# A change to a kernel

A Trainium2 kernel in Tile. Each change is traced through the code before it is run; then its result is given, and at the end why.

## The inputs

From the reference program:

~~~python
D_MODEL = 1024
BATCH = 1
SEQ = 1024
DEPTH = 1
HEAD_DIM = 64
ATTN_Q_HEADS = D_MODEL // (2 * HEAD_DIM)
ATTN_KV_HEADS = ATTN_Q_HEADS // 4
ATTN_GROUP = ATTN_Q_HEADS // ATTN_KV_HEADS
ATTN_WIDTH = ATTN_Q_HEADS * HEAD_DIM
KV_WIDTH = ATTN_KV_HEADS * HEAD_DIM
WINDOW = 128
BLOCK = 128
ROPE_THETA = 500000.0
ROT_DIM = HEAD_DIM // 4
RWKV_HEADS = D_MODEL // (2 * HEAD_DIM)
RWKV_WIDTH = RWKV_HEADS * HEAD_DIM
DECAY_RANK = 64
ICLR_RANK = 64
GATE_RANK = 128
N_BRANCH = 2
D_FF = 4 * D_MODEL
PLE_DIM = 256
NORM_EPS = 1e-6
GN_EPS = 64e-5
O_Q = 0
O_K = O_Q + ATTN_WIDTH
O_V = O_K + KV_WIDTH
O_RWKV = O_V + KV_WIDTH
RWKV_COLS = 3 * RWKV_WIDTH + DECAY_RANK + ICLR_RANK + GATE_RANK
O_GATE = O_RWKV + RWKV_COLS
IN_COLS = O_GATE + N_BRANCH * D_MODEL
kernel_name = 'hybrid_swa_rwkv7_encoder'
_drawn_inputs = setup_inputs
def setup_inputs(seed: int = 0) -> dict:
    key = jax.random.key(seed)
    ks = jax.random.split(key, 32)
    f32 = jnp.float32
    L = DEPTH
    def nrm(k, shape, scale):
        return jax.random.normal(k, shape, f32) * scale
    def gain(k, shape):
        return 1.0 + 0.05 * jax.random.normal(k, shape, f32)
    return {
        'x': nrm(ks[0], (BATCH, SEQ, D_MODEL), 1.0),
        'p': nrm(ks[1], (DEPTH, BATCH, SEQ, PLE_DIM), 1.0),
        'norm_mix': gain(ks[2], (L, D_MODEL)),
        'w_in': nrm(ks[3], (L, D_MODEL, IN_COLS), D_MODEL ** -0.5),
        'shift_mu': jax.random.uniform(ks[4], (L, RWKV_COLS), f32),
        'q_norm': gain(ks[5], (L, HEAD_DIM)),
        'k_norm': gain(ks[6], (L, HEAD_DIM)),
        'sink': nrm(ks[7], (L, ATTN_Q_HEADS), 0.5),
        'w0': jax.random.uniform(ks[8], (L, 2, RWKV_WIDTH), f32, minval=-6.0, maxval=1.0),
        'w2': nrm(ks[9], (L, 2, DECAY_RANK, RWKV_WIDTH), 0.1),
        'a0': nrm(ks[10], (L, 2, RWKV_WIDTH), 0.5),
        'a2': nrm(ks[11], (L, 2, ICLR_RANK, RWKV_WIDTH), ICLR_RANK ** -0.5),
        'g2': nrm(ks[12], (L, GATE_RANK, RWKV_WIDTH), GATE_RANK ** -0.5),
        'k_k': 0.85 + 0.05 * jax.random.normal(ks[13], (L, RWKV_WIDTH), f32),
        'k_a': gain(ks[14], (L, RWKV_WIDTH)),
        'r_k': nrm(ks[15], (L, 2, RWKV_HEADS, HEAD_DIM), 0.1),
        'lnx_w': gain(ks[16], (L, RWKV_WIDTH)),
        'lnx_b': nrm(ks[17], (L, RWKV_WIDTH), 0.02),
        'w_up_attn': nrm(ks[18], (L, ATTN_WIDTH, D_MODEL), ATTN_WIDTH ** -0.5),
        'w_up_rwkv': nrm(ks[19], (L, RWKV_WIDTH, D_MODEL), RWKV_WIDTH ** -0.5),
        'w_out': nrm(ks[20], (L, D_MODEL, D_MODEL), D_MODEL ** -0.5),
        'norm_ffn': gain(ks[21], (L, D_MODEL)),
        'w_ff1': nrm(ks[22], (L, D_MODEL, D_FF), D_MODEL ** -0.5),
        'w_ff2': nrm(ks[23], (L, D_FF, D_MODEL), D_FF ** -0.5),
        'norm_ple': gain(ks[24], (L, D_MODEL)),
        'w_ple_gate': nrm(ks[25], (L, D_MODEL, D_MODEL), D_MODEL ** -0.5),
        'w_ple': nrm(ks[26], (L, PLE_DIM, D_MODEL), PLE_DIM ** -0.5),
    }
def setup_inputs(seed=0):
    import zlib
    import numpy as np
    out = dict(_drawn_inputs(seed))
    spreads = {}
    factors = {'q_norm': 8.0,
     'k_norm': 8.0,
     'sink': 8.0,
     'w2': 4.656,
     'k_k': 3.871,
     'k_a': 3.558,
     'lnx_w': 3.877,
     'lnx_b': 8.0,
     'norm_ple': 26.988}
    for name, (base, spread) in spreads.items():
        noise = np.random.default_rng([zlib.crc32(name.encode()), seed]).standard_normal(out[name].shape)
        drawn = base * np.exp(spread * noise) if base else spread * noise
        out[name] = __import__('jax').numpy.asarray(drawn.astype(out[name].dtype))
    for name, factor in factors.items():
        out[name] = (out[name] * factor).astype(out[name].dtype)
    return out
~~~

## The kernel

This version passes the check below. Parts that the changes do not touch are left out, as marked.

~~~python
from contextlib import ExitStack
import numpy as np
import concourse.bass as bass
import concourse.tile as tile
from concourse import mybir
from concourse._compat import with_exitstack
F32 = mybir.dt.float32
F32R = mybir.dt.float32r
AF = mybir.ActivationFunctionType
ALU = mybir.AluOpType
AX = mybir.AxisListType
PSUM = bass.MemoryType.PSUM
DRAM = bass.MemoryType.DRAM
P = 128
T = 1024
DM = 1024
NT = T // P
KT = DM // P
C = 64
NCH = T // C
NP = 4
NH = 8
ND = 2
FF = 4096
PLE = 256
O_RWKV = 768
O_GATE = 2560
EPS = 1e-6
LOW = 1000000
X1AT = 5
FILL = (96, 6, 6, 8, 10, 10, 10)
GN_EPS = 64e-5
W_SCALE = -0.5 * float(np.exp(np.float64(-0.5)))
PC = {}
# ... lines 35 to 38 left out
NPC = _n
def shape_constants():
    i = np.arange(P)
    one = np.zeros((P, P), np.float32)
    one[(i[:, None] // 64) == (i[None, :] // 64)] = 1.0
    gm = np.zeros((P, ND, P), np.float32)
    s = i[:, None] % 64
    t = i[None, :] % 64
    strict = i[None, :] < 64
    gm[:, 0] = np.where(strict, s < t, s <= t)
    gm[:, 1] = np.where(strict, s > t, s >= t)
    band = np.zeros((P, 3, P), np.float32)
    band[:, 0] = np.where(i[None, :] >= i[:, None], 0.0, -1e30)
    band[:, 2] = np.where(i[None, :] <= i[:, None], 0.0, -1e30)
    inv = np.power(np.float32(500000.0), -np.arange(8, dtype=np.float32) * np.float32(2.0) / np.float32(16))
    ang = np.arange(T, dtype=np.float32)[:, None] * inv[None, :].astype(np.float32)
    cs = np.stack([np.cos(ang), np.sin(ang)], 1).astype(np.float32)
    cs = cs.reshape(NT, P, 2, 8).transpose(1, 0, 2, 3)
    scan = np.ones((P, NCH, C), np.float32)
    scan[:, :, 0] = 0.0
    c = {
        "ident": np.eye(P, dtype=np.float32),
        "one": one,
        "gmask": gm,
# ... lines 63 to 67 left out
def lay_out(inputs):
# ... lines 69 to 81 left out
    out["qkn"] = np.ascontiguousarray(np.concatenate([np.tile(a["q_norm"], 8), np.tile(a["k_norm"], 2), a["sink"]])[None])
# ... lines 83 to 89 left out
def block_kernel(ctx: ExitStack, tc: tile.TileContext, I: dict, out: bass.AP, dbg=None):
    nc = tc.nc
    dbg = dbg or {}
    def dump(name, src):
        if name in dbg:
            nc.sync.dma_start(dbg[name], src)
    def pool(stack, name, bufs=1, **kw):
        return stack.enter_context(tc.tile_pool(name=name, bufs=bufs, reuse_waits="tile", **kw))
    G = pool(ctx, "glob")
    DR = pool(ctx, "dram", space=DRAM)
    def const(name, shape):
        t_ = G.tile(shape, F32, name=name)
        nc.sync.dma_start(t_, I[name])
        return t_
    ra_d = DR.tile([ND, NCH, P, NP, P], F32, name="ra_d")
    bk_d = DR.tile([ND, NCH, P, NP, P], F32, name="bk_d")
    v_d = DR.tile([T, NH * 64], F32, name="v_d")
    sg_d = DR.tile([P, T], F32, name="sg_d")
    bv_d = DR.tile([NP, P, T], F32, name="bv_d")
    at_d = DR.tile([P, NP, T], F32, name="at_d")
    g_d = DR.tile([2 * KT, P, T], F32, name="g_d")
    mg_d = DR.tile([KT, P, T], F32, name="mg_d")
    kT_d = DR.tile([P, 2, 2, T], F32R, name="kT_d")
    qT_d = DR.tile([NT, P, NH, P], F32R, name="qT_d")
    va_d = DR.tile([T, P], F32, name="va_d")
    neghalf = G.tile([P, 1], F32, name="neghalf")
    nc.vector.memset(neghalf, -0.5)
    def rstd_of(pl, ss, n, width, eps):
        ms = pl.tile([P, width], F32, name="ms", tag="rs_ms")
        nc.vector.tensor_scalar(out=ms, in0=ss, scalar1=1.0 / n, scalar2=eps, op0=ALU.mult, op1=ALU.add)
        r = pl.tile([P, width], F32, name="rstd", tag="rs_r")
        nc.gpsimd.tensor_tensor(out=r, in0=ms, in1=neghalf.broadcast_to([P, width]), op=ALU.pow)
        return r
    def split(hi, lo, src, lo_eng=None):
        nc.scalar.copy(hi, src)
        (lo_eng or nc.vector).tensor_tensor(out=lo, in0=src, in1=hi.bitcast(F32), op=ALU.subtract)
    def load_w(pl, tag, src, n, bufs=2, sbufs=2, lo_eng=None, stag=None, parts=1):
        k = src.shape[1]
        hi = pl.tile([P, k, n], F32R, name="whi", tag=tag + "_hi", bufs=bufs)
        lo = pl.tile([P, k, n], F32R, name="wlo", tag=tag + "_lo", bufs=bufs)
        step = k // parts
        for i in range(0, k, step):
            st = pl.tile([P, step, n], F32, name="wst", tag=stag or tag + "_st", bufs=sbufs)
            nc.sync.dma_start(st, src[:, i:i + step])
            split(hi[:, i:i + step], lo[:, i:i + step], st, lo_eng or nc.gpsimd)
        return hi, lo
    def mm3_steps(ps, pairs):
        n = len(pairs)
        for i, (ah, al, bh, bl) in enumerate(pairs):
            nc.tensor.matmul(ps, ah, bh, start=(i == 0), stop=False)
            yield
            nc.tensor.matmul(ps, ah, bl, start=False, stop=False)
            yield
            nc.tensor.matmul(ps, al, bh, start=False, stop=(i == n - 1))
            if i < n - 1:
                yield
    def mm3(ps, pairs):
        n = len(pairs)
        for i, (ah, al, bh, bl) in enumerate(pairs):
            nc.tensor.matmul(ps, ah, bh, start=(i == 0), stop=False)
            nc.tensor.matmul(ps, ah, bl, start=False, stop=False)
            nc.tensor.matmul(ps, al, bh, start=False, stop=(i == n - 1))
    def norm_tile(pl, xt, gain, t):
        xs = pl.tile([P, DM], F32, name="xs", tag="nt_xs")
        ss = pl.tile([P, 1], F32, name="ss", tag="nt_ss")
        nc.scalar.activation(out=xs, in_=xt, func=AF.Square, accum_out=ss)
        r = rstd_of(pl, ss, DM, 1, EPS)
        nc.vector.scalar_tensor_tensor(out=xs, in0=xt, scalar=r, in1=gain, op0=ALU.mult, op1=ALU.mult)
        return xs
    def transpose_steps(pp, tag, xs, hi_of, lo_of, nk=KT):
        for q in range(0, nk, 4):
            w = min(4, nk - q)
            tp = pp.tile([P, 4, P], F32, name="tp", tag=tag, bufs=2)
            for j in range(w):
                nc.tensor.transpose(tp[:, j, :], xs[:, (q + j) * P:(q + j + 1) * P], ident)
            split(hi_of(q, w), lo_of(q, w), tp[:, 0:w, :])
            yield
    def transpose_split(*a, **kw):
        for _ in transpose_steps(*a, **kw):
            pass
    sY, sH1, sH0, sW, sQ, sMM = (ExitStack() for _ in range(6))
    PY = pool(sY, "y", side="right")
    PH1 = pool(sH1, "hT1", side="right")
    PH0 = pool(sH0, "hT0")
    Hh, Hl = [None, None], [None, None]
    for i, ph in ((1, PH1), (0, PH0)):
        Hh[i] = ph.tile([P, KT, 512], F32R, name=f"hh{i}")
        Hl[i] = ph.tile([P, KT, 512], F32R, name=f"hl{i}")
    w_in = I["w_in"].rearrange("(k p) n -> p k n", p=P)
    def proj(c0):
        hi, lo = load_w(PW, "w", w_in[:, :, c0:c0 + P], P, parts=2)
        res = []
        for h in range(2):
            ps = PMM.tile([P, 512], F32, name="mm", tag="mm", bufs=3)
            mm3(ps, [(hi[:, k, :], lo[:, k, :], Hh[h][:, k, :], Hl[h][:, k, :]) for k in range(KT)])
            res.append(ps)
        return res
    def gates(h, pp, **kw):
        for m in range(2 * KT):
            c0 = O_GATE + m * P
            hi, lo = load_w(PWG, "gw", w_in[:, :, c0:c0 + P], P, sbufs=3, parts=2)
            ps = pp.tile([P, 512], F32, name="gmm", **kw)
            yield from mm3_steps(ps, [(hi[:, k, :], lo[:, k, :], Hh[h][:, k, :], Hl[h][:, k, :]) for k in range(KT)])
            th = PWG.tile([P, 512], F32, name="gth", bufs=2)
            nc.scalar.activation(out=th, in_=ps, func=AF.Tanh, scale=0.5)
            nc.sync.dma_start(g_d[m, :, 512 * h:512 * h + 512], th)
            yield
    QW = pool(sQ, "wqkv")
    PMM = pool(sMM, "psA", space=PSUM)
    with ExitStack() as s0:
        A0 = pool(s0, "x0", bufs=2)
        PT0 = pool(s0, "ps0", space=PSUM)
        xts, wq = [], []
        def load_x(t, eng):
            xt = A0.tile([P, DM], F32, name="xt", tag="xt", bufs=4)
            eng.dma_start(xt, I["x"][t * P:(t + 1) * P, :])
            xts.append(xt)
        def load_wq(k, eng):
            st = QW.tile([P, 768], F32, name="wqs", bufs=3)
            eng.dma_start(st, w_in[:, k, 0:768])
            hi = QW.tile([P, 768], F32R, name=f"wqh{k}")
            lo = QW.tile([P, 768], F32R, name=f"wql{k}")
            split(hi, lo, st, nc.vector)
            wq.append((hi, lo))
        load_x(0, nc.sync)
        ident = const("ident", [P, P])
        gain = A0.tile([P, DM], F32, name="gain", bufs=1)
        nc.scalar.dma_start(gain, I["gains"][0:1, :].partition_broadcast(P))
        def normed(t):
            xs = norm_tile(A0, xts[t], gain, t)
            h, tq = divmod(t, 4)
            tsl = slice(tq * P, (tq + 1) * P)
            return transpose_steps(
                PT0, "tp0", xs,
                lambda q, w: Hh[h][:, q:q + w, tsl],
                lambda q, w: Hl[h][:, q:q + w, tsl],
            )
        for _ in normed(0):
            pass
        for k in range(KT):
            load_wq(k, nc.sync)
            if k == X1AT:
                load_x(1, nc.sync)
        cs = QW.tile([P, NT, 2, 8], F32, name="cs")
        nc.sync.dma_start(cs, I["cs"])
        qkn = QW.tile([P, 648], F32, name="qkn")
        nc.sync.dma_start(qkn, I["qkn"].partition_broadcast(P))
        for t in range(2, NT):
            load_x(t, nc.sync)
        gqk = qkn[:, 0:640].rearrange("p (h d) -> p h d", d=64)
        NQK = NH + 2
        parts = []
        def heads(t):
            q2, k4 = parts[t]
            qkT = QW.tile([P, NH + 4, P], F32R, name="qkT", bufs=1)
            for q in range(3):
                tp = PT0.tile([P, 4, P], F32, name="qtp", tag="tp0", bufs=2)
                for j in range(4):
                    src = q2[:, 4 * q + j, :, :] if q < 2 else k4[:, j // 2, j % 2, :, :]
                    nc.tensor.transpose(tp[:, j, :], src.bitcast(F32), ident)
                nc.scalar.copy(qkT[:, 4 * q:4 * q + 4, :], tp)
                yield
            nc.gpsimd.dma_start(qT_d[t], qkT[:, 0:NH, :])
            nc.gpsimd.dma_start(kT_d[:, :, :, t * P:(t + 1) * P], qkT[:, NH:NH + 4, :].rearrange("p (a b) t -> p a b t", a=2))
        for t in range(NT):
            tps = normed(t + 1) if t + 1 < NT else iter(())
            hps = heads(t - 2) if t > 1 else iter(())
            order = {0: tps, 1: hps, 3: tps, 4: hps, 6: hps}
            h, tq = divmod(t, 4)
            tsl = slice(tq * P, (tq + 1) * P)
            qkv = QW.tile([P, 768], F32, name="qkv", bufs=2)
            pss = [PT0.tile([P, 384], F32, name="psq", bufs=3) for _ in range(2)]
            for k in range(KT):
                ah, al = Hh[h][:, k, tsl], Hl[h][:, k, tsl]
                for g in range(2):
                    gs = slice(384 * g, 384 * g + 384)
                    nc.tensor.matmul(pss[g], ah, wq[k][0][:, gs], start=(k == 0), stop=False)
                    nc.tensor.matmul(pss[g], ah, wq[k][1][:, gs], start=False, stop=False)
                    nc.tensor.matmul(pss[g], al, wq[k][0][:, gs], start=False, stop=(k == KT - 1))
                next(order.get(k, iter(())), None)
            for it in (tps, hps):
                for _ in it:
                    pass
            for g in range(2):
                nc.scalar.copy(qkv[:, 384 * g:384 * g + 384], pss[g])
            nc.sync.dma_start(va_d[t * P:(t + 1) * P, :], qkv[:, 640:768])
            qk = qkv[:, 0:640].rearrange("p (h d) -> p h d", d=64)
            qn = QW.tile([P, NQK, 64], F32, name="qn", bufs=1)
            nc.scalar.activation(out=qn, in_=qk, func=AF.Square)
            ss = QW.tile([P, NQK], F32, name="ss2", bufs=1)
            nc.vector.tensor_reduce(out=ss, in_=qn, axis=AX.X, op=ALU.add)
            nc.vector.tensor_scalar(out=ss, in0=ss, scalar1=1.0 / 64, scalar2=EPS, op0=ALU.mult, op1=ALU.add)
            r = QW.tile([P, NQK], F32, name="r2", bufs=1)
            nc.gpsimd.tensor_tensor(out=r, in0=ss, in1=neghalf.broadcast_to([P, NQK]), op=ALU.pow)
            qn = QW.tile([P, NQK, 64], F32, name="qn", bufs=1)
# ... lines 285 to 289 left out
            u = [QW.tile([P, NQK, 8], F32, name=f"u{i}", bufs=1) for i in range(4)]
# ... lines 291 to 296 left out
            q2 = QW.tile([P, NH, 2, 64], F32R, name="q2", bufs=3)
            nc.scalar.copy(q2[:, :, 0, :], qn[:, 0:NH])
            nc.vector.tensor_tensor(out=q2[:, :, 1, :], in0=qn[:, 0:NH], in1=q2[:, :, 0, :].bitcast(F32), op=ALU.subtract)
            k4 = QW.tile([P, 2, 2, 2, 64], F32R, name="k4", bufs=3)
            kt = qn[:, NH:NH + 2]
            for j in range(2):
                nc.scalar.copy(k4[:, :, 0, j, :], kt)
                nc.vector.tensor_tensor(out=k4[:, :, 1, j, :], in0=kt, in1=k4[:, :, 0, 0, :].bitcast(F32), op=ALU.subtract)
            parts.append((q2, k4))
        for t in (NT - 2, NT - 1):
            for _ in heads(t):
                pass
    sQ.close()
    PW = pool(sW, "wA", side="right")
    kT = PY.tile([P, 2, 2, T], F32R, name="kT", tag="yk")
    nc.gpsimd.dma_start(kT, kT_d)
    one = const("one", [P, P])
    gmask = const("gmask", [P, ND, P])
    pc = G.tile([P, NPC], F32, name="pc")
    nc.sync.dma_start(pc, I["pc"])
    one64 = G.tile([P, P], F32, name="one64")
    nc.vector.tensor_scalar_mul(one64, one, 1.0 / 64)
    Dt = G.tile([P, ND, NP, NCH], F32, name="Dt")
    def col(name, j):
        return pc[:, PC[name] + j:PC[name] + j + 1]
    with ExitStack() as s1:
        A1 = pool(s1, "prep")
        PX = pool(s1, "psx", space=PSUM)
        omm = A1.tile([P, 14], F32, name="omm")
        hmu = A1.tile([P, 14], F32, name="hmu")
# ... lines 327 to 329 left out
        hb = A1.tile([P, 16], F32, name="hb")
        w00 = PC["w0"]
        nc.vector.tensor_scalar_mul(hb, pc[:, w00:w00 + 16], 0.5)
        hka = A1.tile([P, 4], F32, name="hka")
        oka = A1.tile([P, 4], F32, name="oka")
        nc.vector.tensor_scalar_mul(hka, pc[:, PC["k_a"]:PC["k_a"] + 4], 0.5)
        nc.vector.tensor_scalar(out=oka, in0=hka, scalar1=-1.0, scalar2=1.0, op0=ALU.mult, op1=ALU.add)
        wa2 = A1.tile([P, ND, 512], F32, name="wa2")
        nc.sync.dma_start(wa2, I["wa2"])
        scan = A1.tile([P, T], F32, name="scan")
        nc.sync.dma_start(scan, I["scan"])
        def shifted(c0, mi):
            pss = proj(c0)
            zr = A1.tile([P, T + 2], F32, name="zr", bufs=2)
            nc.vector.memset(zr[:, 0:1], 0.0)
            nc.vector.memset(zr[:, T + 1:T + 2], 0.0)
            zc = z = A1.tile([P, T], F32, name="z", bufs=4)
            for h in range(2):
                nc.scalar.copy(zr[:, 1 + 512 * h:513 + 512 * h], pss[h])
                nc.scalar.activation(out=zc[:, 512 * h:512 * h + 512], in_=pss[h], func=AF.Copy, scale=omm[:, mi:mi + 1])
            sm = A1.tile([P, T], F32, name="sm", bufs=1)
            nc.gpsimd.tensor_tensor(out=sm, in0=zr[:, 0:T], in1=zr[:, 2:T + 2], op=ALU.add)
            nc.vector.scalar_tensor_tensor(out=z, in0=sm, scalar=hmu[:, mi:mi + 1], in1=zc, op0=ALU.mult, op1=ALU.add)
            return z
        wl = A1.tile([P, T], F32, name="wl")
        z = shifted(O_RWKV + 1536, 12)
        dump("z12", z)
        nc.scalar.activation(out=wl[0:64, :], in_=z[0:64, :], func=AF.Tanh)
        nc.scalar.copy(wl[64:128, :], z[64:128, :])
        z = shifted(O_RWKV + 1664, 13)
        sg = A1.tile([P, T], F32, name="sg", tag="th", bufs=2)
        nc.scalar.activation(out=sg, in_=z, func=AF.Tanh, scale=0.5)
# ... lines 362 to 364 left out
        def lora(d, p, rows, bias_col):
            th = A1.tile([P, T], F32, name="th", bufs=2)
            for h in range(2):
                ps = PX.tile([P, 512], F32, name="px", tag="px", bufs=3)
                nc.tensor.matmul(ps, wa2[rows, d, p * P:(p + 1) * P], wl[rows, 512 * h:512 * h + 512], start=True, stop=True)
                nc.scalar.activation(out=th[:, 512 * h:512 * h + 512], in_=ps, func=AF.Tanh, scale=0.5, bias=hb[:, bias_col:bias_col + 1])
            return th
        def add_bonus(p, rk, vz):
            bv = A1.tile([P, T], F32, name="bv", tag="vt", bufs=1)
            for h in range(2):
                hs = slice(512 * h, 512 * h + 512)
                ps = PX.tile([P, 512], F32, name="px", tag="px", bufs=3)
                nc.tensor.matmul(ps, one, rk[:, hs], start=True, stop=True)
                nc.vector.tensor_tensor(out=bv[:, hs], in0=ps, in1=vz[:, hs], op=ALU.mult)
            nc.sync.dma_start(bv_d[p], bv)
        bonus = None
        for p in range(NP):
            kz = shifted(O_RWKV + 512 + p * P, 4 + p)
            rz = shifted(O_RWKV + p * P, p)
            if bonus:
                add_bonus(*bonus)
            vz = shifted(O_RWKV + 1024 + p * P, 8 + p)
            kk = A1.tile([P, T], F32, name="kk", bufs=1)
            ri = A1.tile([P, T], F32, name="ri", tag="sm", bufs=1)
            sq = A1.tile([P, T], F32, name="sq", tag="th", bufs=2)
            nc.scalar.activation(out=sq, in_=kz, func=AF.Square, scale=col("k_k", p))
            for h in range(2):
                hs = slice(512 * h, 512 * h + 512)
                ps = PX.tile([P, 512], F32, name="px", tag="px", bufs=3)
# ... lines 394 to 400 left out
            for d in range(ND):
                th = lora(d, p, slice(0, 64), d * NP + p)
                nc.vector.tensor_scalar(out=th, in0=th, scalar1=W_SCALE, scalar2=W_SCALE, op0=ALU.mult, op1=ALU.add)
                sl = slice(None) if d == 0 else slice(None, None, -1)
                nc.vector.tensor_tensor_scan(out=th[:, sl], data0=scan, data1=th[:, sl], initial=0.0, op0=ALU.mult, op1=ALU.add)
                Lc = th.rearrange("p (c t) -> p c t", t=C)
                E = A1.tile([P, NCH, C + 1], F32, name="E", bufs=1)
                Ei = A1.tile([P, NCH, C], F32, name="Ei", bufs=1)
# ... lines 409 to 415 left out
                nc.scalar.activation(out=Ei, in_=Lc, func=AF.Exp, scale=-1.0)
                sl = slice(None) if d == 0 else slice(None, None, -1)
                nc.vector.tensor_copy(Dt[:, d, p, sl], E2[:, :, last])
                ra = A1.tile([P, NCH, 2, C], F32, name="ra", bufs=1)
                bk = A1.tile([P, NCH, 2, C], F32, name="bk", bufs=1)
                def ch(x):
                    return x.rearrange("p (c t) -> p c t", t=C)
# ... lines 423 to 425 left out
                kd = A1.tile([P, T], F32, name="kd", bufs=1)
# ... lines 427 to 432 left out
                if d == 0:
                    rk = A1.tile([P, T], F32, name="rk", bufs=1)
# ... lines 435 to 437 left out
                    nc.gpsimd.tensor_tensor(out=rk, in0=rk, in1=rz, op=ALU.mult)
                nc.sync.dma_start(ra_d[d, :, :, p, :].rearrange("c q x -> q c x"), ra.rearrange("q c a t -> q c (a t)"))
                nc.sync.dma_start(bk_d[d, :, :, p, :].rearrange("c q x -> q c x"), bk.rearrange("q c a t -> q c (a t)"))
                if d == 0:
                    vt = A1.tile([P, NT, P], F32, name="vt", bufs=1)
                    for q in range(2):
                        tp = PX.tile([P, 4, P], F32, name="vtp", tag="vtp", bufs=2)
                        for j in range(4):
                            nc.tensor.transpose(tp[:, j, :], vz[:, (4 * q + j) * P:(4 * q + j + 1) * P], ident)
                        nc.scalar.copy(vt[:, 4 * q:4 * q + 4, :], tp)
                    nc.sync.dma_start(v_d[:, p * P:(p + 1) * P].rearrange("(t q) c -> q t c", q=P), vt)
            bonus = (p, rk, vz)
        add_bonus(*bonus)
    sW.close()
    sMM.close()
    sFL = ExitStack()
    PFL = pool(sFL, "psfill", space=PSUM)
    sPG = ExitStack()
    PWG = pool(sPG, "wG", side="right")
    with ExitStack() as s2:
        A2 = pool(s2, "att")
        PA = pool(s2, "psatt", space=PSUM)
        band = A2.tile([P, 3, P], F32, name="band")
        nc.sync.dma_start(band, I["band"])
        V = A2.tile([P, NT, P], F32, name="V")
# ... lines 463 to 465 left out
        sink = A3.tile([P, NH], F32, name="sink")
        nc.sync.dma_start(sink, I["qkn"][:, 640:648].partition_broadcast(P))
        nsink = A3.tile([P, NH], F32, name="nsink")
        nc.vector.tensor_scalar_mul(nsink, sink, -1.0)
        for n in range(NT):
            qT = A3.tile([P, NH, P], F32R, name="qT", bufs=2)
            nc.gpsimd.dma_start(qT, qT_d[n])
            k0, k1 = max(n - 1, 0), min(n + 2, NT)
            nk = k1 - k0
            b0 = k0 - (n - 1)
            pTs = []
            for kv in range(2):
                hs = slice(4 * kv, 4 * kv + 4)
                mx = A3.tile([P, 4], F32, name="mx", bufs=2)
                nm = A3.tile([P, 4], F32, name="nm", bufs=2)
                sums = A3.tile([P, 4], F32, name="sums", bufs=2)
                es = A3.tile([P, 4], F32, name="es", bufs=2)
                sm = A3.tile([P, 4, 3 * P], F32, name="smk", bufs=2)
                for h in range(4):
                    sc = PA.tile([P, nk * P], F32, name="sc", tag="sc", bufs=2)
                    for j in range(2):
                        nc.tensor.matmul(sc, qT[:, 4 * kv + h, :], kT[:, kv, j, k0 * P:k1 * P], start=(j == 0), stop=(j == 1))
                    nc.vector.tensor_tensor_reduce(
                        out=sm[:, h, 0:nk * P], in0=sc, in1=band[:, b0:b0 + nk, :].rearrange("p b t -> p (b t)"), scale=1.0,
                        scalar=-3.0e38, op0=ALU.add, op1=ALU.max, accum_out=mx[:, h:h + 1])
                nc.vector.scalar_tensor_tensor(out=nm, in0=mx, scalar=-0.125, in1=nsink[:, hs], op0=ALU.mult, op1=ALU.min)
                nc.vector.tensor_tensor(out=es, in0=sink[:, hs], in1=nm, op=ALU.add)
                nc.scalar.activation(out=es, in_=es, func=AF.Exp)
                for h in range(4):
                    nc.scalar.activation(out=sm[:, h, 0:nk * P], in_=sm[:, h, 0:nk * P], func=AF.Exp, scale=0.125, bias=nm[:, h:h + 1],
                                         accum_out=sums[:, h:h + 1])
                nc.vector.tensor_tensor(out=es, in0=es, in1=sums, op=ALU.add)
                nc.vector.reciprocal(es, es)
                pT = A3.tile([P, 3, 4, P], F32, name="pT", bufs=3)
                pTs.append(pT)
                for h in range(4):
                    nc.vector.tensor_scalar_mul(sm[:, h, 0:nk * P], sm[:, h, 0:nk * P], es[:, h:h + 1])
                    pt = PA.tile([P, 3, P], F32, name="pt", tag="tp", bufs=3)
                    for j in range(nk):
                        nc.tensor.transpose(pt[:, j, :], sm[:, h, j * P:(j + 1) * P], ident)
                    if h % 2 == 0:
                        nc.vector.tensor_copy(pT[:, 0:nk, h, :], pt[:, 0:nk, :])
                    else:
                        nc.scalar.copy(pT[:, 0:nk, h, :], pt[:, 0:nk, :])
            po = PA.tile([P, 4, P], F32, name="po", tag="po", bufs=1)
            for j in range(nk):
                for kv in range(2):
                    nc.tensor.matmul(po[kv * 64:kv * 64 + 64], V[:, k0 + j, kv * 64:kv * 64 + 64], pTs[kv][:, j, :, :], start=(j == 0), stop=(j == nk - 1))
            at = A3.tile([P, 4, P], F32, name="at", bufs=1)
            nc.scalar.copy(at, po)
            nc.sync.dma_start(at_d[:, :, n * P:(n + 1) * P], at)
            if n == 0:
# ... lines 518 to 520 left out
        with tc.high_priority(offset=-LOW):
            for _ in gates(0, PFL, tag="fill", bufs=2):
                pass
    sH0.close()
    y = PY.tile([P, NP, T], F32, name="y", tag="yk")
    sB, sPB = ExitStack(), ExitStack()
    PB = pool(sPB, "psB", space=PSUM)
    sR, sE, sU = ExitStack(), ExitStack(), ExitStack()
    epi = {}
    wua = I["w_up_attn"].rearrange("(a k p) n -> a p k n", a=2, p=64)
    def beside():
        yield from gates(1, PFL, tag="fill", bufs=2)
        sPG.close()
        sH1.close()
        epi["RWA"] = pool(sR, "rwA", side="right")
        epi["E"] = pool(sE, "epi", side="right")
        UA = pool(sU, "ua", side="right")
        for h in range(2):
            hs = slice(512 * h, 512 * h + 512)
            aTh = UA.tile([P, NP, 512], F32R, name="aTh", bufs=1)
            aTl = UA.tile([P, NP, 512], F32R, name="aTl", bufs=1)
            for k in range(NP):
                at = UA.tile([P, 512], F32, name="atl", bufs=2)
                nc.sync.dma_start(at, at_d[:, k, hs])
                split(aTh[:, k, :], aTl[:, k, :], at)
            for m in range(KT):
                st = UA.tile([P, NP, P], F32, name="wust", bufs=1)
                for a in range(2):
                    nc.sync.dma_start(st[a * 64:a * 64 + 64], wua[a][:, :, m * P:(m + 1) * P])
                hi = UA.tile([P, NP, P], F32R, name="wuhi", bufs=2)
                lo = UA.tile([P, NP, P], F32R, name="wulo", bufs=2)
                split(hi, lo, st, nc.gpsimd)
                g = UA.tile([P, 512], F32, name="gta", bufs=1)
                nc.sync.dma_start(g, g_d[m, :, hs])
                ps = PFL.tile([P, 512], F32, name="uaps", tag="fill", bufs=2)
# ... lines 556 to 558 left out
                yield
        sU.close()
    filler = beside()
    def fill(n=1 << 30):
        for _ in range(n):
            if next(filler, 0) == 0:
                break
    def tset(ap, e):
        v = ap.rearrange("q (a t) -> q a t", a=4)
        return v[:, 1:3, :] if e == 0 else v[:, 0::3, :]
    rw = [None, None]
    def epilogue(e):
        E_ = epi["E"]
        rp = epi["RWA"] if e == 0 else epi["RWB"]
        rwh = rp.tile([P, NP, 512], F32R, name=f"rwh{e}")
        rwl = rp.tile([P, NP, 512], F32R, name=f"rwl{e}")
        rw[e] = (rwh, rwl)
        if e == 0:
            epi["g2"] = E_.tile([P, 512], F32, name="g2")
            nc.sync.dma_start(epi["g2"], I["g2"])
            epi["eps"] = E_.tile([P, 1], F32, name="gne")
            nc.vector.memset(epi["eps"], GN_EPS)
        sge = E_.tile([P, 2, 256], F32, name="sge", bufs=1)
        nc.sync.dma_start(sge, tset(sg_d, e))
        for p in range(NP):
            bv = E_.tile([P, 2, 256], F32, name="bve", bufs=1)
            nc.sync.dma_start(bv, tset(bv_d[p], e))
            yv = tset(y[:, p, :], e)
            ps = PB.tile([P, 2, 256], F32, name="mups", tag="gps", bufs=2)
            nc.tensor.matmul(ps, one64, yv, start=True, stop=True)
            yd = E_.tile([P, 2, 256], F32, name="yd", bufs=1)
            nc.vector.tensor_tensor(out=yd, in0=yv, in1=ps, op=ALU.subtract)
            sq = E_.tile([P, 2, 256], F32, name="ysq", bufs=1)
            nc.scalar.activation(out=sq, in_=yd, func=AF.Square)
            ps = PB.tile([P, 2, 256], F32, name="vaps", tag="gps", bufs=2)
# ... lines 594 to 599 left out
            ps = PB.tile([P, 2, 256], F32, name="gps2", tag="gps", bufs=2)
# ... lines 601 to 606 left out
    NB = 4
    BG1 = pool(sB, "gm1")
    BG0 = pool(sB, "gm0")
    BI = pool(sB, "inv")
    BP = pool(sB, "prod")
    sBC = ExitStack()
    B = pool(sBC, "chunks")
    gm = [[bg.tile([P, NB, NH, P], F32, name=f"gm{i}{d}") for d in range(ND)] for i, bg in ((0, BG0), (1, BG1))]
    Sb = [[B.tile([P, ND, 2, 2, 64], F32, name=f"Sb{g}{i}") for i in range(2)] for g in range(2)]
    for t_ in Sb[0] + Sb[1]:
        nc.gpsimd.memset(t_, 0.0)
    Sc = [None, None]
    own = [slice(0, 64), slice(64, 128)]
    oth = [slice(64, 128), slice(0, 64)]
    def products(s, d):
        b, ci = divmod(s, NB)
        c = s if d == 0 else NCH - 1 - s
        r_ = BP.tile([P, NP, P], F32, name="rap", bufs=2)
        nc.sync.dma_start(r_, ra_d[d, c])
        b_ = BP.tile([P, NP, P], F32, name="bkp", bufs=2)
        nc.sync.dma_start(b_, bk_d[d, c])
        for q in range(2):
            rows = slice(q * 64, q * 64 + 64)
            ps = PB.tile([P, NP, P], F32, name="gps", tag="gps", bufs=2)
# ... lines 631 to 636 left out
    def inverse(b):
        gp = [gm[b % 2][d].rearrange("s c h t -> s (c h) t") for d in range(ND)]
        Lp = BI.tile([P, 32, 32], F32, name="Lp", tag="inv", bufs=3)
# ... lines 640 to 645 left out
        Z = BI.tile([P, 32, 32], F32, name="Z", tag="inv", bufs=3)
        nc.gpsimd.memset(Z, 0.0)
        nc.gpsimd.memset(Z.rearrange("p r c -> p (r c)")[:, ::33], 1.0)
        tmp = BI.tile([P, 256], F32, name="tmp")
# ... lines 650 to 656 left out
        Zn = BI.tile([P, 32, 32], F32, name="Zn", tag="inv", bufs=3)
        Zt = BI.tile([P, 32, 32], F32, name="Zt", tag="inv", bufs=3)
        nc.vector.transpose(out=Zn.rearrange("r p c -> r c p"), in_=Z.rearrange("p r c -> p c r"))
        nc.vector.transpose(out=Zt.rearrange("c p r -> c r p"), in_=Z)
        for d in range(ND):
            src = Zt if d == 0 else Zn
            for k in range(2):
                rows = slice(d * 64 + k * 32, d * 64 + k * 32 + 32)
                nc.scalar.copy(gp[d][rows, :, k * 32:k * 32 + 32], src[rows])
        zs[b] = (Zn, Zt)
    def inverse_off(b):
# ... lines 668 to 671 left out
        Q = BI.tile([P, 32, 32], F32, name="Q", tag="inv", bufs=3)
        for hp in range(2):
            qs = PB.tile([P, 16, 32], F32, name="qps", tag="gps", bufs=2)
            for j in range(16):
                i = 16 * hp + j
                mm = nc.tensor.matmul(qs[f_q, j, :], gp[0][f_l, i, 32:64], Zn[f_l, i, :], start=True, stop=True)
                if i == 0:
                    tc.keep_in_program_order(mm)
                nc.tensor.matmul(qs[b_q, j, :], gp[1][b_l, i, 0:32], Zt[b_l, i, :], start=True, stop=True)
            nc.scalar.copy(Q[f_q, 16 * hp:16 * hp + 16, :], qs[f_q])
            nc.scalar.copy(Q[b_q, 16 * hp:16 * hp + 16, :], qs[b_q])
        for hp in range(2):
            qs = PB.tile([P, 16, 32], F32, name="qps", tag="gps", bufs=2)
            for j in range(16):
                i = 16 * hp + j
                nc.tensor.matmul(qs[f_l, j, :], Q[f_q, i, :], Zt[f_q, i, :], start=True, stop=True)
                nc.tensor.matmul(qs[b_l, j, :], Q[b_q, i, :], Zn[b_q, i, :], start=True, stop=True)
            nc.scalar.copy(gp[0][f_l, 16 * hp:16 * hp + 16, 32:64], qs[f_l])
            nc.scalar.copy(gp[1][b_l, 16 * hp:16 * hp + 16, 0:32], qs[b_l])
    ch_ra, ch_tm, ch_uv = {}, {}, {}
    def operands(s):
        cd = (s, NCH - 1 - s)
        for d in range(ND):
            r_ = B.tile([P, NP, P], F32, name="rac", bufs=4)
            nc.sync.dma_start(r_, ra_d[d, cd[d]])
            b_ = B.tile([P, NP, P], F32, name="bkc", bufs=2)
            nc.sync.dma_start(b_, bk_d[d, cd[d]])
            tp = PB.tile([P, NP, P], F32, name="tmps", tag="gps", bufs=2)
            for q in range(NP):
                nc.tensor.transpose(tp[:, q, :], b_[:, q, :], ident)
            t_ = B.tile([P, NH, 64], F32, name="tm", bufs=4)
            nc.scalar.copy(t_, tp.rearrange("p q (h j) -> p (q h) j", h=2))
            ch_ra[s, d], ch_tm[s, d] = r_, t_
        for g in range(2):
            UV = B.tile([P, ND, 4, 64], F32, name=f"UV{g}", bufs=2)
            for d in range(ND):
                nc.sync.dma_start(UV[oth[d], d], v_d[cd[d] * C:(cd[d] + 1) * C, 256 * g:256 * g + 256].rearrange("t (h i) -> t h i", i=64))
                nc.gpsimd.memset(UV[own[d], d], 0.0)
            ch_uv[s, g] = UV
    def w_part(s, g):
        ci, gs, h0, UV = s % NB, gm[(s // NB) % 2], 4 * g, ch_uv[s, g]
        wp = PB.tile([P, 4, 64], F32, name="wps", tag="ch", bufs=3)
# ... lines 714 to 724 left out
        Wt = B.tile([P, 4, 64], F32, name=f"Wt{g}", bufs=1)
        nc.vector.tensor_copy(Wt, wp)
        return Wt
    def u_part(s, g, Wt):
        ci, gs, h0, UV = s % NB, gm[(s // NB) % 2], 4 * g, ch_uv[s, g]
        up = PB.tile([P, 4, 64], F32, name="ups", tag="ch", bufs=3)
        for d in range(ND):
            for h in range(4):
                nc.tensor.matmul(up[own[d], h, :], gs[d][own[d], ci, h0 + h, 0:64], Wt[own[d], h, :], start=True, stop=True)
        nc.vector.tensor_copy(UV[own[0], 0], up[own[0]])
        nc.scalar.copy(UV[own[1], 1], up[own[1]])
    def s_part(s, g):
        h0, UV = 4 * g, ch_uv[s, g]
        sp = PB.tile([P, ND, 2, 64], F32, name="sps", tag="ch", bufs=3)
# ... lines 739 to 745 left out
        if s > 0:
            Tc = B.tile([P, ND, 2, 64], F32, name=f"Tc{g}", bufs=1)
# ... lines 748 to 751 left out
        Sc[g] = B.tile([P, ND, 2, 64], F32, name=f"Sc{g}", bufs=2)
        (nc.gpsimd if s > 0 else nc.vector).tensor_tensor(out=Sc[g], in0=Tc, in1=dec, op=ALU.mult)
    def y_part(s, g):
        ci, gs, h0, UV = s % NB, gm[(s // NB) % 2], 4 * g, ch_uv[s, g]
        cd = (s, NCH - 1 - s)
        yp = PB.tile([P, ND, 2, C], F32, name="yps", tag="yp", bufs=1)
# ... lines 758 to 764 left out
        for d in range(ND):
            yo = y[:, 2 * g:2 * g + 2, cd[d] * C:(cd[d] + 1) * C]
            if s < NCH // 2:
                nc.scalar.copy(yo, yp[:, d])
            else:
                nc.vector.tensor_tensor(out=yo, in0=yo, in1=yp[:, d], op=ALU.add)
# ... lines 771 to 777 left out
    inverse_off(0)
    ep = None
    for s in range(NCH):
        b, ci = divmod(s, NB)
        todo = [(t, d) for t in ahead.get(s, ()) for d in range(ND)]
        def between(k):
            for _ in range(min(2 if len(todo) > 2 else 1, len(todo))):
                products(*todo.pop(0))
            fill(FILL[k + (0 if s < NCH // 2 else 3)])
# ... lines 787 to 804 left out
        if s > 11:
            next(ep)
    sBC.close()
    for _ in ep:
        pass
    ep = epilogue(1)
    for p in range(NP):
        if p == 0:
            fill()
            PW2 = pool(sE, "wC", side="right")
            epi["RWB"] = pool(sE, "rwB", side="right")
        next(ep)
    for _ in ep:
        pass
    dump("y", y)
    sB.close()
    sX, sM, sO = ExitStack(), ExitStack(), ExitStack()
    AC = pool(sM, "act")
    WO1 = pool(sO, "wo1")
    wov = I["w_out"].rearrange("(k p) n -> p k n", p=P)
    wo = {}
    wur = I["w_up_rwkv"].rearrange("(k p) n -> p k n", p=P)
    mTh, mTl = [None, None], [None, None]
    for e in (1, 0):
        mTh[e] = AC.tile([P, KT, 512], F32R, name=f"mh{e}", tag=f"a{e}", bufs=1)
        mTl[e] = AC.tile([P, KT, 512], F32R, name=f"ml{e}", tag=f"b{e}", bufs=1)
    for e in range(2):
        for m in range(KT):
            hi, lo = load_w(PW2, "wu", wur[:, :, m * P:(m + 1) * P], P, bufs=2, sbufs=2)
            g = PW2.tile([P, 2, 256], F32, name="g1t", bufs=2)
            nc.sync.dma_start(g, tset(g_d[KT + m], e))
            mg = PW2.tile([P, 2, 256], F32, name="mgt", bufs=2)
            nc.sync.dma_start(mg, tset(mg_d[m], e))
            ps = PFL.tile([P, 2, 256], F32, name="mmc", tag="fill", bufs=2)
# ... lines 839 to 842 left out
        if e == 0:
            wo[0] = load_w(WO1, "wo0", wov[:, :, 0:256], 256, bufs=1, sbufs=1, stag="wo_st")
    sPB.close()
    sFL.close()
    sE.close()
    sR.close()
    sY.close()
    XP = pool(sX, "x1", side="right")
    x1 = [XP.tile([P, DM], F32, name=f"x1_{t}") for t in range(NT)]
    torder = [2, 3, 4, 5, 0, 1, 6, 7]
    with ExitStack() as s7:
        WO2 = pool(s7, "wo2", side="right")
        PO = pool(s7, "psO", space=PSUM)
        for n in (1, 2, 3):
            wo[n] = load_w(WO2, f"wo{n}", wov[:, :, 256 * n:256 * n + 256], 256, bufs=1, sbufs=1, stag="wo_st",
                           lo_eng=nc.vector if n == 1 else None)
        def out_proj(i, ns):
            t = torder[i]
            e, tq = divmod(i, 4)
            tsl = slice(tq * P, (tq + 1) * P)
            for n in ns:
                nsl = slice(256 * n, 256 * n + 256)
                hi, lo = wo[n]
                ps = PO.tile([P, 256], F32, name="mmo", tag="mm", bufs=3)
                mm3(ps, [(mTh[e][:, k, tsl], mTl[e][:, k, tsl], hi[:, k, :], lo[:, k, :]) for k in range(KT)])
                nc.vector.scalar_tensor_tensor(out=x1[t][:, nsl], in0=ps, scalar=0.5, in1=x1[t][:, nsl], op0=ALU.mult, op1=ALU.add)
        for i in range(NT):
            t = torder[i]
            nc.sync.dma_start(x1[t], I["x"][t * P:(t + 1) * P, :])
            out_proj(i, (0,))
        sO.close()
        F1 = pool(sM, "ff1")
        gainf = F1.tile([P, DM], F32, name="gainf")
# ... lines 876 to 878 left out
        def load_w1(f):
            w1[f] = load_w(F1, "w1", w1v[:, :, f * P:(f + 1) * P], P, bufs=2, sbufs=1)
        load_w1(0)
        Fh, Fl = [None, None], [None, None]
        for i in range(NT):
            out_proj(i, (1, 2, 3))
            e, tq = divmod(i, 4)
            if tq == 3:
                Fh[e] = AC.tile([P, KT, 512], F32R, name=f"fh{e}", tag=f"a{e}", bufs=1)
                Fl[e] = AC.tile([P, KT, 512], F32R, name=f"fl{e}", tag=f"b{e}", bufs=1)
                for u in range(4):
                    t = torder[4 * e + u]
                    xs = norm_tile(F1, x1[t], gainf, t)
                    transpose_split(
                        PO, "tpf", xs,
                        lambda q, w: Fh[e][:, q:q + w, u * P:(u + 1) * P],
                        lambda q, w: Fl[e][:, q:q + w, u * P:(u + 1) * P],
                    )
        load_w1(1)
    if "x1" in dbg:
        for t in range(NT):
            nc.sync.dma_start(dbg["x1"][t * P:(t + 1) * P, :], x1[t])
    sF = ExitStack()
    F2 = pool(sF, "ff2", side="right")
    sPS = ExitStack()
    PF = pool(sPS, "psF", space=PSUM)
    GF = 2
    NG = FF // P // GF
    sP = ExitStack()
    hid, w2t = {}, {}
    def ff1(g):
        for f in range(g * GF, g * GF + GF):
# ... lines 911 to 914 left out
            hh = F2.tile([P, T], F32R, name="hidh", bufs=4)
            hl = F2.tile([P, T], F32R, name="hidl", bufs=4)
            for e in range(2):
                es = slice(512 * e, 512 * e + 512)
                ps = PF.tile([P, 512], F32, name="ff1ps", tag="ff1", bufs=3)
                mm3(ps, [(hi[:, k, :], lo[:, k, :], Fh[e][:, k, :], Fl[e][:, k, :]) for k in range(KT)])
                r = F2.tile([P, 512], F32, name="relu", bufs=2)
                nc.scalar.activation(out=r, in_=ps, func=AF.Relu)
                sq = F2.tile([P, 512], F32, name="rsq", bufs=1)
# ... lines 924 to 926 left out
    def ff2(g):
        fs = range(g * GF, g * GF + GF)
        for i in range(NT):
            t = torder[i]
            tsl = slice(i * P, (i + 1) * P)
            for n in range(2):
                nsl = slice(512 * n, 512 * n + 512)
                ps = PF.tile([P, 512], F32, name="ff2ps", tag="ff2", bufs=3)
                mm3(ps, [(hid[f][0][:, tsl], hid[f][1][:, tsl], w2t[f][0][:, 0, nsl], w2t[f][1][:, 0, nsl]) for f in fs])
                nc.vector.tensor_tensor(out=x1[t][:, nsl], in0=x1[t][:, nsl], in1=ps, op=ALU.add)
# ... lines 937 to 940 left out
    ff1(NG - 1)
    sM.close()
    PLEW = pool(sP, "plew")
    gainp = PLEW.tile([P, DM], F32, name="gainp")
# ... lines 945 to 954 left out
    for t in torder:
        xs = norm_tile(E2, x1[t], gainp, t)
        hph = E2.tile([P, KT, P], F32R, name="hph", bufs=2)
        hpl = E2.tile([P, KT, P], F32R, name="hpl", bufs=2)
        transpose_split(PF, "tpf", xs, lambda q, w: hph[:, q:q + w, :], lambda q, w: hpl[:, q:q + w, :])
        pt = E2.tile([P, PLE], F32, name="pt", bufs=2)
        nc.sync.dma_start(pt, I["p"][t * P:(t + 1) * P, :])
        pph = E2.tile([P, 2, P], F32R, name="pph", bufs=2)
        ppl = E2.tile([P, 2, P], F32R, name="ppl", bufs=2)
        transpose_split(PF, "tpf", pt, lambda q, w: pph[:, q:q + w, :], lambda q, w: ppl[:, q:q + w, :], nk=2)
        o = E2.tile([P, DM], F32, name="o", bufs=2)
        for n in range(2):
            nsl = slice(512 * n, 512 * n + 512)
            pw = PF.tile([P, 512], F32, name="pwps", tag="ff2", bufs=3)
            mm3(pw, [(pph[:, k, :], ppl[:, k, :], wph[:, k, nsl], wpl[:, k, nsl]) for k in range(2)])
            th = E2.tile([P, 512], F32, name="pth", bufs=2)
            for m in range(2):
                gh, gl = wg[2 * n + m]
                ps = PF.tile([P, 256], F32, name="plps", tag="ff1", bufs=3)
# ... lines 974 to 982 left out
_INS = [
# ... lines 984 to 986 left out
def kernel(**inputs):
# ... lines 988 to 992 left out
    for name in _INS:
        a = laid[name]
        arrays[f"in_{name}_dram"] = a
        I[name] = nc.dram_tensor(f"in_{name}_dram", a.shape, mybir.dt.from_np(a.dtype), kind="ExternalInput").ap()
    o = nc.dram_tensor("out_0_dram", (T, DM), F32, kind="ExternalOutput").ap()
# ... lines 998 to 1002 left out
~~~

## The check

Each version is built for the chip and then run in the instruction-level simulator with its race detector on. The run must end, and the outputs must be finite and agree with the reference within bounds. A version can fail by a data race, a semaphore race, a deadlock, NaN or inf, wrong values, a read of memory that it has not written, or a refusal by the build. The simulator fills memory that was never written with NaN and refuses most reads of bytes that still belong to an earlier tile. Tile gives a tile its slot at its first write; tiles of one tag take their slots in the order in which the code first writes them, while other ready work may be reordered; a deadlock over slots is found when the kernel is built.

## Change 1, to the kernel above

~~~diff
--- before.py
+++ after.py
@@ -156,10 +156,10 @@
         r = rstd_of(pl, ss, DM, 1, EPS)
         nc.vector.scalar_tensor_tensor(out=xs, in0=xt, scalar=r, in1=gain, op0=ALU.mult, op1=ALU.mult)
         return xs
-    def transpose_steps(pp, tag, xs, hi_of, lo_of, nk=KT):
+    def transpose_steps(pp, tag, xs, hi_of, lo_of, nk=KT, bufs=2):
         for q in range(0, nk, 4):
             w = min(4, nk - q)
-            tp = pp.tile([P, 4, P], F32, name="tp", tag=tag, bufs=2)
+            tp = pp.tile([P, 4, P], F32, name="tp", tag=tag, bufs=bufs)
             for j in range(w):
                 nc.tensor.transpose(tp[:, j, :], xs[:, (q + j) * P:(q + j + 1) * P], ident)
             split(hi_of(q, w), lo_of(q, w), tp[:, 0:w, :])
@@ -167,7 +167,7 @@
     def transpose_split(*a, **kw):
         for _ in transpose_steps(*a, **kw):
             pass
-    sY, sH1, sH0, sW, sQ, sMM = (ExitStack() for _ in range(6))
+    sY, sH1, sH0, sW, sQ, sMM, sA = (ExitStack() for _ in range(7))
     PY = pool(sY, "y", side="right")
     PH1 = pool(sH1, "hT1", side="right")
     PH0 = pool(sH0, "hT0")
@@ -197,7 +197,7 @@
     QW = pool(sQ, "wqkv")
     PMM = pool(sMM, "psA", space=PSUM)
     with ExitStack() as s0:
-        A0 = pool(s0, "x0", bufs=2)
+        A0 = pool(sA, "x0", bufs=2)
         PT0 = pool(s0, "ps0", space=PSUM)
         xts, wq = [], []
         def load_x(t, eng):
@@ -220,9 +220,10 @@
             h, tq = divmod(t, 4)
             tsl = slice(tq * P, (tq + 1) * P)
             return transpose_steps(
-                PT0, "tp0", xs,
+                PMM, "mm", xs,
                 lambda q, w: Hh[h][:, q:q + w, tsl],
                 lambda q, w: Hl[h][:, q:q + w, tsl],
+                bufs=3,
             )
         for _ in normed(0):
             pass
@@ -255,6 +256,11 @@
             tps = normed(t + 1) if t + 1 < NT else iter(())
             hps = heads(t - 2) if t > 1 else iter(())
             order = {0: tps, 1: hps, 3: tps, 4: hps, 6: hps}
+            if t == NT - 1:
+                sA.close()
+                PW = pool(sW, "wA", side="right")
+                hp6 = heads(NT - 2)
+                order = {0: hps, 1: hps, 2: hps, 5: hp6, 6: hp6, 7: hp6}
             h, tq = divmod(t, 4)
             tsl = slice(tq * P, (tq + 1) * P)
             qkv = QW.tile([P, 768], F32, name="qkv", bufs=2)
@@ -303,11 +309,10 @@
                 nc.scalar.copy(k4[:, :, 0, j, :], kt)
                 nc.vector.tensor_tensor(out=k4[:, :, 1, j, :], in0=kt, in1=k4[:, :, 0, 0, :].bitcast(F32), op=ALU.subtract)
             parts.append((q2, k4))
-        for t in (NT - 2, NT - 1):
-            for _ in heads(t):
-                pass
+        z12 = proj(O_RWKV + 1536)
+        for _ in heads(NT - 1):
+            pass
     sQ.close()
-    PW = pool(sW, "wA", side="right")
     kT = PY.tile([P, 2, 2, T], F32R, name="kT", tag="yk")
     nc.gpsimd.dma_start(kT, kT_d)
     one = const("one", [P, P])
@@ -338,8 +343,8 @@
         nc.sync.dma_start(wa2, I["wa2"])
         scan = A1.tile([P, T], F32, name="scan")
         nc.sync.dma_start(scan, I["scan"])
-        def shifted(c0, mi):
-            pss = proj(c0)
+        def shifted(c0, mi, pss=None):
+            pss = pss or proj(c0)
             zr = A1.tile([P, T + 2], F32, name="zr", bufs=2)
             nc.vector.memset(zr[:, 0:1], 0.0)
             nc.vector.memset(zr[:, T + 1:T + 2], 0.0)
@@ -352,7 +357,7 @@
             nc.vector.scalar_tensor_tensor(out=z, in0=sm, scalar=hmu[:, mi:mi + 1], in1=zc, op0=ALU.mult, op1=ALU.add)
             return z
         wl = A1.tile([P, T], F32, name="wl")
-        z = shifted(O_RWKV + 1536, 12)
+        z = shifted(O_RWKV + 1536, 12, z12)
         dump("z12", z)
         nc.scalar.activation(out=wl[0:64, :], in_=z[0:64, :], func=AF.Tanh)
         nc.scalar.copy(wl[64:128, :], z[64:128, :])
@@ -370,6 +375,13 @@
                 nc.scalar.activation(out=th[:, 512 * h:512 * h + 512], in_=ps, func=AF.Tanh, scale=0.5, bias=hb[:, bias_col:bias_col + 1])
             return th
         def add_bonus(p, rk, vz):
+            vt = A1.tile([P, NT, P], F32, name="vt", bufs=1)
+            for q in range(2):
+                tp = PX.tile([P, 4, P], F32, name="vtp", tag="vtp", bufs=2)
+                for j in range(4):
+                    nc.tensor.transpose(tp[:, j, :], vz[:, (4 * q + j) * P:(4 * q + j + 1) * P], ident)
+                nc.scalar.copy(vt[:, 4 * q:4 * q + 4, :], tp)
+            nc.sync.dma_start(v_d[:, p * P:(p + 1) * P].rearrange("(t q) c -> q t c", q=P), vt)
             bv = A1.tile([P, T], F32, name="bv", tag="vt", bufs=1)
             for h in range(2):
                 hs = slice(512 * h, 512 * h + 512)
@@ -438,14 +450,6 @@
                     nc.gpsimd.tensor_tensor(out=rk, in0=rk, in1=rz, op=ALU.mult)
                 nc.sync.dma_start(ra_d[d, :, :, p, :].rearrange("c q x -> q c x"), ra.rearrange("q c a t -> q c (a t)"))
                 nc.sync.dma_start(bk_d[d, :, :, p, :].rearrange("c q x -> q c x"), bk.rearrange("q c a t -> q c (a t)"))
-                if d == 0:
-                    vt = A1.tile([P, NT, P], F32, name="vt", bufs=1)
-                    for q in range(2):
-                        tp = PX.tile([P, 4, P], F32, name="vtp", tag="vtp", bufs=2)
-                        for j in range(4):
-                            nc.tensor.transpose(tp[:, j, :], vz[:, (4 * q + j) * P:(4 * q + j + 1) * P], ident)
-                        nc.scalar.copy(vt[:, 4 * q:4 * q + 4, :], tp)
-                    nc.sync.dma_start(v_d[:, p * P:(p + 1) * P].rearrange("(t q) c -> q t c", q=P), vt)
             bonus = (p, rk, vz)
         add_bonus(*bonus)
     sW.close()
~~~

### Trace

1. The hunks, in order.
 - `transpose_steps` gains `bufs=2`, passed to the `tp` tile.
 - A seventh ExitStack, `sA`, is created.
 - `A0` ("x0") is entered on `sA` instead of `s0`.
 - `normed` takes its PSUM tiles from `PMM`, tag "mm", `bufs=3`, instead of `PT0` "tp0".
 - At `t == NT - 1`, `sA` is closed, `PW` is opened on the right, `hp6 = heads(6)` is made, and `order` becomes `{0,1,2: hps; 5,6,7: hp6}`.
 - After the t loop, `z12 = proj(O_RWKV + 1536)` comes first, then only `heads(NT - 1)` is drained. The old loop drained heads 6 and 7.
 - The later `PW = pool(...)` is gone.
 - `shifted` takes an optional `pss`, and the first call passes `z12`.
 - The `vt` block moves from the `d == 0` branch into `add_bonus`.

2. PSUM banks in the first phase. "mm" has 3 buffers of [P,512] fp32, which is 2 KiB or one bank each. The new `tp` in that tag is [P,4,128], also 2 KiB. `PT0` still holds "tp0" with 2 buffers for `heads`, and `psq` with 3 of 1536 bytes padded to a bank. The total is 3+2+3 = 8 banks, which is all of them. It fits.

3. Do the "mm" slots lock up? `normed` uses two tiles per call for t = 0..7. Each is released after its `split`, whose destinations are long-lived `Hh`/`Hl`. Then `proj` takes two tiles for z12, and the `shifted` call reads both. No other "mm" tile is first written between them, since `heads(7)` uses "tp0". The second `shifted` takes one slot and then one freed by z12's copies. This closes.

4. SBUF at t = 7. `A0` per partition: xt 4×4096, gain 4096, nt_xs 2×4096, plus small ones, about 28 KiB. `PW`: hi 2×4096, lo 2×4096, staging 2×2048 (parts=2, step 4), so 20 KiB. `PW` is opened after `sA.close()`, so 20 KiB replaces 28 KiB in a layout that fitted with `A0`. The left stack has x0 above wqkv, so the close is in stack order. The right stack is y, hT1, wA, as before. No growth.

5. Is `A0` used after its close? `normed(t + 1)` last runs at t = 6 with argument 7. Its `norm_tile` runs at the call, and its transposes are drained at the end of trip 6 by `for it in (tps, hps)`. At t = 7, `tps = iter(())`. All eight x tiles are consumed by then. If `wA` lands on bytes of x0, the pool release brings the waits, because the old readers are recorded accesses.

6. Names. `proj` reads `PW` as a closure variable, bound at t = 7 before the call after the loop. `pss or proj(c0)` sees a two-element list, which is truthy, so no second projection occurs. `z12` uses column 768+1536 in both places. Operands of the projection are complete: `Hh[0]`, `Hh[1]` are full after normed(7).

7. `heads` by hand. The generator runs `for q in range(3)`: four transposes, `nc.scalar.copy(qkT[...], tp)`, `yield`. Only after the loop come `nc.gpsimd.dma_start(qT_d[t], qkT[:, 0:NH, :])` and the `kT_d[:, :, :, t * P:(t + 1) * P]` store. So three `next` calls give q = 0, 1, 2 and stop at the third yield. The two stores need a fourth resumption.

8. Middle trip, t = 4. `order = {0: tps, 1: hps, 3: tps, 4: hps, 6: hps}`: heads(2) gets three resumptions at k = 1, 4, 6. Then `for it in (tps, hps): for _ in it` resumes it a fourth time, and both stores are issued. Heads 0 to 4 are thus stored on trips 2 to 6.

9. Last trip, t = 7. `hps = heads(5)` gets resumptions at k = 0, 1, 2, and the drain after the k loop issues its stores. `hp6` gets resumptions at k = 5, 6, 7. `parts[6]` exists since trip 6 appended it. k = 7 is the last of `range(KT)`, so the count is exactly three.

10. Who gives `hp6` its fourth resumption? The drain tuple is `(tps, hps)`, and `hp6` is not in it. After the loop only `heads(NT - 1)`, a fresh generator for t = 7, is exhausted. `hp6` appears nowhere else in the diff. Dropping a suspended generator does not run the statements after its yield. So `qT_d[6]` and columns 768..895 of `kT_d` are never stored.

11. Readers of those bytes. `kT = PY.tile(...)`, then `nc.gpsimd.dma_start(kT, kT_d)` copies all of [P,2,2,T], including columns 768..895. In the attention loop `nc.gpsimd.dma_start(qT, qT_d[n])` with n = 6 reads the other missing part. Both DRAM tiles are single tiles in `DR` with `bufs=1`, and `heads` is the only printed writer of either. The read is of memory nothing wrote, and the fill there is NaN. For n = 5, 6, 7 the score matmul would take NaN keys, since k0..k1 covers block 6.

12. Does an earlier build stop intervene? `qkT` has `bufs=1`, and at k = 5 the copy of hp6 needs the slot of heads(5), whose stores are traced after k = 7. Those stores depend only on the three finished copies of heads(5) and sit on the GpSimd queue. Nothing before them there needs hp6. The PE could wait for "tp0" behind hp6's first copy, but that copy waits only for those DMAs. Ready work may be reordered, so there is no cycle. The slot of hp6's `qkT` has its copies as its only accessors and is then released to heads(7).

13. The q2/k4 ring of 3: t = 7 first writes the slot of part 4, read by heads(4) on trip 6. Parts 5, 6, 7 then coexist. Fine.

14. The moved `vt` block. `vt` and `bv` share tag "vt" with one slot. `bv` follows `vt` in `add_bonus`, and its first write waits for the `v_d` store. `vz` was already kept alive until `add_bonus` for `vz[:, hs]`, so the 4-slot z ring is unchanged: kz', rz' are written before it, vz' after. Each p = 0..3 still gets its `v_d` columns, with `add_bonus(*bonus)` serving p = 3. `operands`, partly left out, prints its `v_d` read, which comes in the later chunk phase.

15. Forecast. The space, slot and ordering changes all close. The missing fourth resumption of `hp6` holds on every schedule. The first consequence is the whole-tensor load of `kT_d`, which reads a 128-column block that no instruction wrote. The NaN that follows in the scores is a result of that read, so reporting as NaN is the nearest alternative. The expected failure is a read of never-written memory.

Verdict before the run: it reads memory that it has not written, or goes out of bounds (chance of passing: 3 in 100).

### Result

The version produced NaN or inf.

~~~text
NonfiniteError: kT_d_68 has 65536 nan elements, 12.5%
~~~

## Trying a fix

Step 10 found this: `hp6` lacks its fourth resumption. The message's 65536 elements are 128×2×2×128, block 6's columns of `kT_d`; 12.5% is one block of eight. One repair is to exhaust `hp6`; doing so before `heads(NT - 1)` keeps the interleaving and issues `qT_d[6]` too.

~~~diff
--- before.py
+++ after.py
@@ -311,6 +311,7 @@
             parts.append((q2, k4))
         z12 = proj(O_RWKV + 1536)
-        for _ in heads(NT - 1):
-            pass
+        for it in (hp6, heads(NT - 1)):
+            for _ in it:
+                pass
     sQ.close()
     kT = PY.tile([P, 2, 2, T], F32R, name="kT", tag="yk")
~~~

The drain resumes `hp6` past its third yield, so both stores of block 6 are issued, and all eight blocks reach `kT_d` and `qT_d`. The one `qkT` slot now also waits for those stores before `heads(7)` writes it; they are traced earlier, so no cycle follows. No tile or bank is added. What remains is a fault that the NaN hid, perhaps in the moved `vt` block, whose shared slot and z ring count out correctly. Chance of passing: 90 in 100.

The patched version passed the check.

The run confirms that exhausting `hp6` was the missing step and that the moved `vt` block and the early projection pass with it; no run tested either alone. The patched version was not run on a chip. The patch cures the fault and gives up no part of the change: the three early resumptions of `hp6` stay where the change put them. No other printed generator is left unfinished.

## Why change 1 failed

The rule that decides is in the code: a generator runs only as far as it is resumed, so statements after its last yield need one resumption more than there are yields; the NaN fill comes from the stated check. Before the change, the closing loop exhausted heads 6 and 7. On a chip, by the code, attention would read whatever DRAM held for block 6, so results would be harmed (not run).

The trace in hindsight. The cause was reached, but the reported kind was not: step 15 says "The expected failure is a read of never-written memory", while the run reported NaN, which that step had called the nearest alternative; the message names `kT_d` itself, not the scores. Steps 7 to 10 decided it. A detail is false too: step 14 calls `operands` partly left out, but it is printed whole; its calls are not printed. The build finished, which settles step 12's question about a slot cycle on `qkT` for the failing version, and the fit of steps 2 and 4. The patched version passed with the moved `vt` block, so step 14's conclusion about it stands. Nothing here ran on a chip.

To carry over. When a generator is resumed by hand, count its yields against the `next` calls. Where statements that must run follow its last yield, as in `heads`, check that each generator made, here `hp6`, gets one resumption more, from a drain or from another `next`.
